# A change to a kernel

A Trainium2 kernel in Tile. Each change is traced through the code before it is run; then its result is given, and at the end why.

## The inputs

From the reference program:

~~~python
D_MODEL = 2048
BATCH = 1
SEQ = 256
DEPTH = 1
CHUNK = 64
D_MIX = D_MODEL
D_LRU = D_MIX // 2
D_POOL = D_MIX - D_LRU
LRU_HEADS = 16
LRU_HEAD_DIM = D_LRU // LRU_HEADS
CONV_WIDTH = 4
LRU_C = 8.0
POOL_WINDOWS = (2, 4, 8, 16)
POOL_GROUPS = len(POOL_WINDOWS)
POOL_GROUP_DIM = D_POOL // POOL_GROUPS
D_FF = ((8 * D_MODEL + 3 * 256 - 1) // (3 * 256)) * 256
N_MOD = 6
EPS = 1e-6
RET_HEADS = 4
RET_HEAD_DIM = 256
RET_WIDTH = RET_HEADS * RET_HEAD_DIM
RET_CHUNK = 128
RET_ROPE_THETA = 10000.0
MOBA_HEADS = 8
MOBA_HEAD_DIM = 128
MOBA_WIDTH = MOBA_HEADS * MOBA_HEAD_DIM
MOBA_BLOCK = 256
MOBA_TOPK = 3
MOBA_Q_CHUNK = 64
ROPE_THETA = 500000.0
ROT_DIM = MOBA_HEAD_DIM // 4
D_FF_2 = 5632
CONV_WIDTH_2 = 3
IN_SIZES = (RET_WIDTH, RET_WIDTH, RET_WIDTH, RET_WIDTH,
            MOBA_WIDTH, MOBA_WIDTH, MOBA_WIDTH,
            D_MODEL, D_MODEL)
IN_TOTAL = sum(IN_SIZES)
_drawn_inputs = setup_inputs
def setup_inputs(seed=0):
    out = dict(first_inputs(seed))
    for name, value in second_inputs(seed + 1).items():
        if name != "x":
            out[name + "_2"] = value
    return out
def setup_inputs(seed=0):
    import zlib
    import numpy as np
    out = dict(_drawn_inputs(seed))
    spreads = {}
    factors = {'g_norm_mix': 3.073,
     'b_conv': 3.804,
     'b_rg_a': 8.0,
     'b_rg_i': 8.0,
     'g_norm_ffn': 3.075,
     'ret_norm_w_2': 3.356,
     'conv_b_2': 8.0}
    for name, (base, spread) in spreads.items():
        noise = np.random.default_rng([zlib.crc32(name.encode()), seed]).standard_normal(out[name].shape)
        drawn = base * np.exp(spread * noise) if base else spread * noise
        out[name] = __import__('jax').numpy.asarray(drawn.astype(out[name].dtype))
    for name, factor in factors.items():
        out[name] = (out[name] * factor).astype(out[name].dtype)
    return out
~~~

## The kernel

This version passes the check below. Parts that the changes do not touch are left out, as marked.

~~~python
import math
from collections import deque
from contextlib import ExitStack
import numpy as np
import concourse.bass as bass
import concourse.tile as tile
from concourse import mybir
from concourse._compat import with_exitstack
P = 128
T = 256
D = 2048
KT = D // P
F = mybir.dt.float32
R = mybir.dt.float32r
AF = mybir.ActivationFunctionType
OP = mybir.AluOpType
EPS = 1e-6
NH = 44
# ... lines 19 to 25 stand in the diff
def _vec_layout():
    n = 0
    for name, cols in (("b_ada", 96), ("g_norm_mix", 16), ("g_norm_ffn", 16), ("g_norm_final", 16),
                       ("attn_norm_w_2", 16), ("ffn_norm_w_2", 16), ("final_norm_w_2", 16),
                       ("w_conv", 32), ("b_conv", 8), ("b_rg_a", 8), ("b_rg_i", 8),
                       ("lru_lambda", 8), ("ls_pool", 8), ("ret_norm_w_2", 8),
                       ("conv_w_2", 264), ("conv_b_2", 88)):
        VEC[name] = (n, cols)
        n += cols
    return n
# ... lines 36 to 47 stand in the diff
        ada.append(SH2 * 16 + k)
    def some_ada(n=1):
# ... lines 50 to 71 stand in the diff
    for part, (h0, h1) in enumerate(PARTS):
        for j in range(h0, h1):
            if j < PROG:
                continue
            w(("w", "gate1", j, col_chunk("w_ffn_gate", j)))
            some_ada()
# ... lines 78 to 84 stand in the diff
    for h in range(8):
        w(("w", "mq", h, col_chunk(W, 32 + h)))
    for h in range(8):
        w(("w", "mk", h, col_chunk(W, 40 + h)))
    for nb in range(2):
        for k0 in range(0, KT, 4):
# ... lines 91 to 100 left out
    for m in range(16 + AHEAD):
# ... lines 102 to 104 left out
        if m >= AHEAD:
            mm = m - AHEAD
            w(("w", "ups", mm, [("w_ret_up_2", k, mm) for k in range(8)] + [("w_moba_up_2", k, mm) for k in range(8)]))
    for m in range(16):
        w(("w", "out2", m, col_chunk("w_out_2", m)))
    for part, (h0, h1) in enumerate(PARTS):
# ... lines 111 to 117 stand in the diff
class Tiles:
    def __init__(self, kern, name, hl):
        self.kern, self.name, self.hl, self.units, self.done = kern, name, hl, {}, set()
        self.per = 2 if hl else 4
    def unit(self, i):
        if i not in self.units:
            shape, dt = ([P, 2, 2 * T], R) if self.hl else ([P, 4, T], F)
            self.units[i] = self.kern.unit(shape, dt, self.name)
        return self.units[i]
    def put(self, k, done=True):
        if done:
            self.done.add(k)
        return self.unit(k // self.per)[:, k % self.per]
    def __getitem__(self, k):
        while k not in self.done:
            self.kern.advance()
        return self.unit(k // self.per)[:, k % self.per]
    def pair(self, k, parts=P):
        self[k], self[k + 1]
        return self.unit(k // self.per)[:parts, k % self.per:k % self.per + 2]
class Kernel:
    def __init__(self, ctx, tc, ins, out):
        self.tc, self.nc, self.ins, self.out = tc, tc.nc, ins, out
        self.plan = make_plan()
        pool = lambda name, bufs, **k: ctx.enter_context(tc.tile_pool(name=name, bufs=bufs, **k))
# ... lines 143 to 152 stand in the diff
        ctx.enter_context(tc.manual_schedule())
        self.banks = [psum.tile([P, 512], F, name=f"bank{i}") for i in range(8)]
# ... lines 155 to 160 stand in the diff
    def tmp(self, n=T, name="tmp"):
        return (self.tmps if n <= T else self.tmps2).tile([P, n], F, tag="tmp", name=name)
    def hl(self, name):
        return Tiles(self, name, True)
    def f32(self, name):
        return Tiles(self, name, False)
# ... lines 167 to 175 stand in the diff
        return b
    def v(self, name, i=None, n=1):
        o, c = VEC[name]
        if i is None:
            return self.vec[:, o:o + c]
        return self.vec[:, o + i:o + i + n]
    def mm(self, out, lhsT, rhs, start, stop):
        self.nc.tensor.matmul(out, lhsT, rhs, start=start, stop=stop, skip_group_check=True)
    def later(self, n, *stages, when=None):
        def run():
            if when is not None and not when():
                self.push(1, run)
                return
            stages[0]()
            if len(stages) > 1:
                self.later(1, *stages[1:])
        self.push(n, run)
# ... lines 193 to 195 left out
    def advance(self):
        assert self.pending
        self.now += 1
        self.run_due()
    def run_due(self):
        while True:
            due = sorted((p for p in self.pending if p[0] <= self.now), key=lambda p: p[:2])
            if not due:
                return
            self.pending = [p for p in self.pending if p[0] > self.now]
            for p in due:
# ... lines 207 to 216 stand in the diff
            t = self.raws.tile([P, D], F, tag="raw", name="raw")
            nc.sync.dma_start(t, self.ins["ada"][self.ada_n])
            self.ada_n += 1
        elif it[0] == "keep":
            t = [self.unit([P, 8, P], name=it[1]) for _ in range(2)]
# ... lines 222 to 224 left out
        else:
            t = self.raws.tile([P, D], F, tag="raw", name="raw")
            nc.sync.dma_start(t, self.ins["ws"][self.w_n])
            self.w_n += 1
        self.loaded[n] = t
    def run(self):
# ... lines 231 to 238 stand in the diff
                raw = self.loaded.pop(n)
                for i in range(2):
# ... lines 241 to 276 stand in the diff
        self.pump()
        getattr(self, "s_" + it[1])(it[2], half, wh, wl, it[3])
    def prod2(self, bank, wh, wl, x, start, stop):
        self.mm(bank, wh, x, start, False)
        self.mm(bank[:, T:], wl, x[:, :T], False, stop)
    def prod3(self, acc, wh, wl, x, start, stop):
        self.mm(acc, wh, x[:, :T], start, False)
        self.mm(acc, wh, x[:, T:], False, False)
        self.mm(acc, wl, x[:, :T], False, stop)
    def col_group(self, X, half, wh, wl, tiles, three, *stages, when=None):
        if half == 0:
            self.cur = self.main_bank()
        b = self.cur
        for s in range(8):
            k = tiles[half * 8 + s][1]
            first, last = half == 0 and s == 0, half == 1 and s == 7
            if three:
                self.prod3(b[:, :T], wh[:, s], wl[:, s], X(k), first, last)
            else:
                self.prod2(b, wh[:, s], wl[:, s], X(k), first, last)
        if half == 1:
# ... lines 298 to 311 stand in the diff
            y = get(False)
            if scale is None:
                nc.scalar.copy(y[:, :T], src())
            else:
                nc.scalar.activation(y[:, :T], src(), AF.Copy, scale=scale)
        def lo():
            y = get(True)
            if scale is None:
                nc.vector.tensor_sub(y[:, T:], src(), y[:, :T].bitcast(F))
            else:
                nc.vector.scalar_tensor_tensor(y[:, T:], src(), scale, y[:, :T].bitcast(F), op0=OP.mult, op1=OP.subtract)
        return hi, lo
    def accumulate(self, acc, sq, first):
        if first:
            self.nc.gpsimd.tensor_copy(acc, sq)
        else:
            self.nc.gpsimd.tensor_add(acc, acc, sq)
    def new_acc(self):
        return self.accs.tile([P, T], F, tag="acc", name="acc")
# ... lines 331 to 335 left out
    def rsqrt_stages(self, src, scale, y, cols=2):
# ... lines 337 to 349 left out
    def spread_stages(self, cols, out):
        nc = self.nc
        st = {}
# ... lines 353 to 356 left out
        def product():
            st["b"] = self.side_bank()
            for j in range(2):
                self.mm(st["b"][:, j * P:(j + 1) * P], self.ones, st["d"][j], j == 0, True)
        def copy():
            nc.scalar.copy(out, st["b"][:, :T])
        return diag, product, copy
    def norm_factor(self, n, acc):
        self.rb_ready = False
        st = {}
        y = self.tin(2, "vy")
        def sums():
            st["s"] = self.token_sums(acc)
        def ready():
            self.rb_ready = True
        one, two = self.rsqrt_stages(lambda: st["s"], 1.0 / D, y)
        diag, product, copy = self.spread_stages(y, self.rb)
        self.later(n, sums, one, lambda: (two(), diag()), product, lambda: (copy(), ready()))
    def has_rb(self):
        return self.rb_ready
    def started(self):
        nc, ins, cs = self.nc, self.ins, self.consts
        self.vec = cs.tile([P, NVEC], F, name="vec")
# ... lines 380 to 387 stand in the diff
        for i in range(2):
# ... lines 389 to 395 stand in the diff
        for c in self.cact:
            nc.scalar.activation(c, c, AF.Silu)
        self.b1 = cs.tile([P, 32], F, name="b1")
        self.gs = cs.tile([P, 16], F, name="gs")
        self.sh = cs.tile([P, 16], F, name="sh")
        self.gt = cs.tile([P, 16], F, name="gt")
# ... lines 402 to 404 left out
        nc.vector.tensor_scalar(self.b1[:, :16], self.v("b_ada", SC1 * 16, 16), 1.0, None, op0=OP.add)
        nc.vector.tensor_scalar(self.b1[:, 16:], self.v("b_ada", SC2 * 16, 16), 1.0, None, op0=OP.add)
        self.X = self.hl("X")
        def squares(k0):
            for k in range(k0, k0 + 8):
                sq = self.tmp()
                nc.scalar.activation(sq, self.x[:, k], AF.Square)
                self.accumulate(self.acc, sq, k == 0)
        def consts():
# ... lines 414 to 416 left out
        self.acc = self.new_acc()
# ... lines 418 to 420 left out
    def log_sigmoid_stages(self):
# ... lines 422 to 438 left out
        def last():
# ... lines 440 to 445 left out
    def ada_done(self, i):
        nc = self.nc
        mod, k = divmod(i, 16)
        if mod in (SH1, SH2):
# ... lines 450 to 453 left out
            sc = SC1 if mod == SH1 else SC2
            o = 0 if mod == SH1 else 16
            g = self.v("g_norm_mix" if mod == SH1 else "g_norm_ffn", k)
            nc.vector.scalar_tensor_tensor(self.gs[:, k:k + 1], self.mod[:, sc * 16 + k:sc * 16 + k + 1],
                                           self.b1[:, o + k:o + k + 1], g, op0=OP.add, op1=OP.mult)
            nc.vector.tensor_add(self.sh[:, k:k + 1], self.mod[:, i:i + 1], self.v("b_ada", i))
            if mod == SH1:
                self.later(1, *self.modulated_stages(k), when=self.has_rb)
        elif k == 15 and mod in (GT1, GT2):
            c = slice(mod * 16, mod * 16 + 16)
            nc.vector.tensor_add(self.gt, self.mod2[:, 0, c], self.mod2[:, 1, c])
            nc.vector.tensor_add(self.gt, self.gt, self.v("b_ada", mod * 16, 16))
    def modulated_stages(self, k):
        nc = self.nc
        X = self.X
        def one():
            t = self.tmp()
            nc.gpsimd.tensor_mul(t, self.x[:, k], self.rb)
            nc.scalar.activation(t, t, AF.Identity, scale=self.gs[:, k:k + 1], bias=self.sh[:, k:k + 1])
            y = X.put(k)
# ... lines 474 to 502 stand in the diff
        while d < w:
            o = bufs[i % 2]
            nc.gpsimd.tensor_add(o[:, :, d:], src[:, :, d:], src[:, :, :T - d])
            nc.gpsimd.tensor_copy(o[:, :, :d], src[:, :, :d])
            src = o
            d *= 2
# ... lines 509 to 515 stand in the diff
        for d in range(2):
            b = self.side_bank()
            for c in range(2):
# ... lines 519 to 538 stand in the diff
            self.mm(b[:, T:], self.w_gates[1][:, t], st["y"], False, True)
        def acts():
            b = st["g"]
            tr, ti, t2 = self.tmp(), self.tmp(), self.tmp()
            nc.scalar.activation(tr, b[:, :T], AF.Tanh, scale=0.5, bias=self.hb[:, t:t + 1])
            nc.scalar.activation(ti, b[:, T:], AF.Tanh, scale=0.5, bias=self.hb[:, 8 + t:9 + t])
            lp, ln = self.l4[:, t:t + 1], self.l4[:, 8 + t:9 + t]
            a = self.la.put(t)
            nc.scalar.activation(a, tr, AF.Exp, scale=lp, bias=lp)
            nc.scalar.activation(t2, tr, AF.Tanh, scale=ln, bias=ln)
# ... lines 549 to 598 stand in the diff
            if k == 0:
                while self.pending:
                    self.advance()
                self.X = self.hl("X")
                self.later(0, *self.modulated_stages(0))
# ... lines 604 to 609 left out
        if k == KT - 1 and half == 1:
            self.hid = self.hl("hid")
            hid = self.hid
            for j in range(PROG):
# ... lines 614 to 617 left out
                def mul(j=j, st=st):
                    nc.vector.tensor_mul(st["g"], self.banks[j][:, T:], st["g"])
                first = (lambda gate=gate, mul=mul: (gate(), mul()),) if j == 0 else (gate, mul)
# ... lines 621 to 623 left out
        hid = self.hid
        return self.split_stages(lambda d: hid.put(j % PARTS[1][0], d), src)
    def s_gate1(self, j, half, wh, wl, tiles):
        if half == 0 and j == PARTS[1][0]:
            self.hid = self.hl("hid")
        st = {}
        def add(b, t):
            self.nc.vector.tensor_add(t, b[:, :T], t)
            st["t"] = t
# ... lines 633 to 637 left out
    def s_up1(self, j, half, wh, wl, tiles):
        st = {}
        def add(b, t):
            self.nc.vector.tensor_add(t, b[:, :T], t)
            self.nc.vector.tensor_mul(t, t, self.sg.pop(j))
            st["t"] = t
        self.col_group(lambda k: self.X[k], half, wh, wl, tiles, False, add, *self.hid_stages(j, lambda: st["t"]),
                       when=lambda: j in self.sg)
    def down(self, half, wh, wl, tiles, part, evac):
        h0, h1 = PARTS[part]
# ... lines 648 to 657 stand in the diff
        def evac(m, b):
            x = self.x[:, m]
            g = self.gt[:, m:m + 1]
# ... lines 661 to 666 stand in the diff
            if m == 0:
                self.accA, self.accB = self.new_acc(), self.new_acc()
                self.X = self.hl("X")
            X = self.X
            hi, lo = self.split_stages(lambda d: X.put(m, d), lambda: x, self.gw[:, m:m + 1])
            def squares():
                hi()
                for acc, sc in ((self.accA, 1.0), (self.accB, self.v("g_norm_final", m))):
                    sq = self.tmp()
# ... lines 676 to 682 left out
    def load_consts2(self):
# ... lines 684 to 687 left out
        self.mask2 = self.consts.tile([P, T], F, name="mask2")
        nc.scalar.dma_start(self.mask2, self.ins["mask2"])
        self.decay = [self.decays[:, T * h:T * h + T] for h in range(4)]
        self.cosr, self.sinr = self.tabs[:, :T], self.tabs[:, T:2 * T]
        self.mcos, self.msin = self.tabs[:32, 2 * T:3 * T], self.tabs[:32, 3 * T:]
    def between(self, n):
        nc = self.nc
        self.rb_ready = False
        st = {}
# ... lines 697 to 715 left out
        def end():
            cc()
            ca()
            nc.vector.tensor_mul(self.cosr, self.cosr, self.rb)
            nc.vector.tensor_mul(self.sinr, self.sinr, self.rb)
            self.rb_ready = True
        def final(k):
# ... lines 723 to 729 stand in the diff
            setattr(self, name, self.f32(name))
        q = getattr(self, name)
        def evac(b, t):
            nc.vector.tensor_add(t, b[:, :T], t)
            nc.vector.tensor_mul(q.put(h), t, self.rb)
            if h % 2:
                self.later(1, *self.moba_rotary(q, h - 1))
        self.col_group(lambda k: self.X[k], half, wh, wl, tiles, False, evac, when=self.has_rb)
    def s_mq(self, *a):
        self.moba_qk("mq", *a)
    def s_mk(self, *a):
# ... lines 741 to 760 stand in the diff
        if half == 0 and k0 == 0:
            self.vb = [self.main_bank(), self.main_bank()]
            if nb == 0:
                setattr(self, name, [self.unit([P, 1024], name=name) for _ in range(2)])
        for kk in range(2):
# ... lines 766 to 768 left out
            for j in range(2):
                xh, xl = x[:, j * P:(j + 1) * P], x[:, T + j * P:T + (j + 1) * P]
                self.mm(self.vb[j], xh, w4h, k == 0, False)
                self.mm(self.vb[j], xh, w4l, False, False)
                self.mm(self.vb[j], xl, w4h, False, k == KT - 1)
        if half == 1 and k0 == KT - 4:
            t = getattr(self, name)
            vb = self.vb
# ... lines 777 to 782 stand in the diff
                if nb == 1 and name == "rv":
                    self.rv_ready = True
            self.later(1, evac)
# ... lines 786 to 790 left out
    def moba_head(self, h):
        nc = self.nc
        st = {}
        scale = 128.0 ** -0.5
        parts = ((0, P), (P, 3 * P))
        def scores():
# ... lines 797 to 800 left out
        def exps():
# ... lines 802 to 812 left out
        def normal():
            rs = self.tin(2, "rs")
            s = st["p"]
            nc.vector.reciprocal(rs, st["sm"])
# ... lines 817 to 827 stand in the diff
            self.mm(b[:, :T], v[0], st["pt"][:, :T], True, False)
            self.mm(b[:, P:T], v[1], st["pt"][:, T:3 * P], False, True)
# ... lines 830 to 836 stand in the diff
            setattr(self, name, self.f32(name))
        q = getattr(self, name)
        def evac(b, tt):
            nc.vector.tensor_add(q.put(t), b[:, :T], tt)
        def rotary():
            if t % 2:
# ... lines 843 to 848 left out
                def rest():
                    nc.vector.tensor_sub(x1, x1, s1)
                    nc.vector.tensor_add(x2, x2, s2)
# ... lines 852 to 861 left out
        st = {}
        def evac(b, tt):
            nc.vector.tensor_add(tt, b[:, :T], tt)
            nc.vector.tensor_mul(tt, tt, self.rb)
            st["t"] = tt
# ... lines 867 to 871 left out
    def ret_head(self, h):
        nc = self.nc
        st = {}
# ... lines 875 to 892 left out
        def squares():
            ss = self.tin(2, "ss")
            for i in range(2):
                sq = self.tmp()
# ... lines 897 to 900 left out
        def scaled():
# ... lines 902 to 906 left out
        def turn():
            b = st["t"] = self.side_bank()
            o = st["o"]
            for i in range(2):
                for d in range(2):
                    nc.tensor.transpose(b[:, d * T + i * P:d * T + (i + 1) * P],
                                        o[:, i * T + d * P:i * T + (d + 1) * P], self.ident)
        def gated():
            for d in range(2):
                i = 2 * h + d
                t = self.tmp()
# ... lines 918 to 924 stand in the diff
        g = getattr(self, name)
        st = {}
        def evac(b, t):
            self.nc.vector.tensor_add(t, b[:, :T], t)
            self.nc.vector.tensor_mul(t, t, self.rb)
            st["t"] = t
# ... lines 931 to 945 left out
        src = self.oret if half == 0 else self.omoba
        for s in range(8):
            self.prod2(b, wh[:, s], wl[:, s], src[s], s == 0, s == 7)
        st = {}
# ... lines 950 to 976 left out
        def add(b):
            nc.vector.tensor_add(x, b[:, :T], x)
            nc.vector.tensor_add(x, b[:, T:], x)
        def square():
            hi()
            sq = self.tmp()
            nc.scalar.activation(sq, x, AF.Square)
            self.accumulate(self.acc, sq, m == 0)
            if m == 15:
                self.norm_factor(1, self.acc)
# ... lines 987 to 1001 left out
        cw = lambda j: self.v("conv_w_2", j * 88 + i)
# ... lines 1003 to 1006 left out
    def s_a2(self, j, half, wh, wl, tiles):
        if half == 0 and j in (0, PARTS[1][0]):
            self.hid = self.hl("hid")
        st = {}
        def conv(b, t):
            st["y"] = self.conv2(b, t, j)
# ... lines 1013 to 1016 left out
    def s_b2(self, j, half, wh, wl, tiles):
        st = {}
        def conv(b, t):
            st["y"] = y = self.conv2(b, t, NH + j)
            self.nc.vector.tensor_mul(y, y, self.sg.pop(j))
        self.col_group(lambda k: self.X[k], half, wh, wl, tiles, False, conv, *self.hid_stages(j, lambda: st["y"]),
                       when=lambda: j in self.sg)
    def s_down2(self, info, half, wh, wl, tiles):
        nc = self.nc
        part = info[0]
        def evac(m, b):
            x = self.x[:, m]
# ... lines 1029 to 1040 stand in the diff
        self.down(half, wh, wl, tiles, part, evac)
    def finish(self):
        nc = self.nc
        for q in range(4):
# ... lines 1045 to 1052 stand in the diff
    Kernel(ctx, tc, ins, out).run()
def constants():
    i = np.arange(T, dtype=np.float64)
    c2 = np.zeros((P, 2048), np.float64)
    j = np.arange(P)[:, None]
# ... lines 1058 to 1066 left out
    ang = (pos[:, None] * f[None, :]).astype(np.float32).T.astype(np.float64)
    c2[0:16, 1536:1792] = c2[16:32, 1536:1792] = np.cos(ang)
    c2[0:16, 1792:], c2[16:32, 1792:] = -np.sin(ang), np.sin(ang)
    m = np.where(np.arange(P)[None, :] <= j, 0.0, -1e30)
    mask2 = np.concatenate([np.zeros((P, P)), m], 1)
# ... lines 1072 to 1082 stand in the diff
    plan = make_plan()
    src = {}
    for n in ("w_in", "w_out", "w_ffn_gate", "w_ffn_up", "w_ffn_down", "w_in_2", "w_ret_up_2", "w_moba_up_2",
              "w_out_2", "w_ffn_up_2", "w_ffn_down_2"):
        src[n] = a[n][0]
# ... lines 1088 to 1092 left out
        src[n] = bd.reshape(8 * P, P)
# ... lines 1094 to 1096 left out
    ada = np.empty((96, P, D), f32)
    iw = ia = 0
    for it in plan:
# ... lines 1100 to 1118 left out
    ins = {n: nc.dram_tensor(n, v.shape, mybir.dt.from_np(v.dtype), kind="ExternalInput").ap() for n, v in arrays.items()}
# ... lines 1120 to 1125 left out
~~~

## The check

Each version is built for the chip and then run in the instruction-level simulator with its race detector on. The run must end, and the outputs must be finite and agree with the reference within bounds. A version can fail by a data race, a semaphore race, a deadlock, NaN or inf, wrong values, a read of memory that it has not written, or a refusal by the build. The simulator fills memory that was never written with NaN and refuses most reads of bytes that still belong to an earlier tile. Tile gives a tile its slot at its first write; tiles of one tag take their slots in the order in which the code first writes them, while other ready work may be reordered; a deadlock over slots is found when the kernel is built. The race detector takes semaphore waits and drains, with what follows from them, as order. Queue order serves between TensorE's matmuls and transposes, except in the row-tile case below; on another engine it does not order a compute instruction's write after an earlier compute instruction's read, whatever the distance. It also counts as data races, when nothing orders them, two engines on one PSUM bank and 32-partition quadrant, reads included; two matmuls from different row tiles of one tiling mode into one bank and quadrant; and two Pool instructions in which different Q7 cores both read or both write the same 16 partitions, the cores being counted from each operand's start partition. A wait on an engine's compute instruction covers its earlier compute instructions. Most reads of SBUF or PSUM bytes last written under another tensor's name are refused, padding included.

## Change 1, to the kernel above

~~~diff
--- before.py
+++ after.py
@@ -19,7 +19,8 @@
 PARTS = ((0, 22), (22, 44))
 PROG = 8
 AHEAD = 3
-POOL_SHARE = {"xp": 3, "xr": 3, "gr": 3, "out1": 3, "prog": 3}
+POOL_ORDER = (3, 2, 1, 0)
+POOL_SHARE = {"mix": 3, "xp": 3, "out1": 3, "prog": 3}
 POOL_WINDOWS = (2, 4, 8, 16)
 SH1, SC1, GT1, SH2, SC2, GT2 = range(6)
 VEC = {}
@@ -36,12 +37,12 @@
 NVEC = _vec_layout()
 def col_chunk(w, m, kts=range(KT)):
     return [(w, k, m) for k in kts]
+def down_tiles(w, h0, h1):
+    first = [(w, k, m) for m in range(2) for k in range(h0, h1 - 2)] + [(w, k, m) for m in range(2) for k in (h1 - 2, h1 - 1)]
+    return first + [(w, k, m) for m in range(2, 16) for k in range(h0, h1)]
 def make_plan():
     plan = []
     w = plan.append
-    for k in range(KT):
-        w(("ada", SC1 * 16 + k))
-        w(("ada", SH1 * 16 + k))
     ada = deque([GT1 * 16 + k for k in range(16)])
     for k in range(KT):
         ada.append(SC2 * 16 + k)
@@ -50,22 +51,27 @@
         for _ in range(n):
             if ada:
                 w(("ada", ada.popleft()))
-    w(("keep", "pool", None, [("w_pool", 4 * g + 2 * c + d, 0) for g in range(4) for c in range(2) for d in range(2)]))
-    for m in range(16, 24):
-        w(("w", "xp", m - 16, col_chunk("w_in", m)))
-        some_ada()
-    w(("keep", "gates", None, [("w_rg_a", t, 0) for t in range(8)] + [("w_rg_i", t, 0) for t in range(8)]))
-    for m in range(0, 8):
-        w(("w", "xr", m, col_chunk("w_in", m)))
-        some_ada()
-    for m in range(8, 16):
-        w(("w", "gr", m - 8, col_chunk("w_in", m)))
-        some_ada()
+    for k in range(KT):
+        w(("ada", SC1 * 16 + k))
+        w(("ada", SH1 * 16 + k))
+        if k == KT - 1:
+            w(("keep", "gates", None, [("w_rg_a", t, 0) for t in range(8)] + [("w_rg_i", t, 0) for t in range(8)]))
+        w(("w", "mix", k, [("w_in", k, m) for m in range(16)]))
+    for i, g in enumerate(POOL_ORDER):
+        for c in range(2):
+            w(("w", "xp", 2 * g + c, col_chunk("w_in", 16 + 2 * g + c)))
+            some_ada()
+        if i == 0:
+            w(("keep", "pool", None, [("w_pool", 4 * g + 2 * c + d, 0) for g in range(4) for c in range(2) for d in range(2)]))
+    late = [8 + 2 * g + c for g in POOL_ORDER for c in range(2)]
     for m in range(16):
-        w(("w", "out1", m, col_chunk("w_out", m, list(range(8, 16)) + list(range(8)))))
+        if m < 2:
+            w(("w", "out1", m, [("w_out", k, j) for j in range(2) for k in (late if m else range(8))]))
+        else:
+            w(("w", "out1", m, col_chunk("w_out", m, list(range(8)) + late)))
         some_ada()
     for k in range(KT):
-        some_ada(2 if k >= KT - len(ada) // 2 else 0)
+        some_ada(len(ada) - 2 * (KT - 1 - k))
         w(("w", "prog", k, [("w_ffn_gate", k, j) for j in range(PROG)] + [("w_ffn_up", k, j) for j in range(PROG)]))
     assert not ada
     ada.extend(GT2 * 16 + k for k in range(16))
@@ -78,7 +84,7 @@
             w(("w", "up1", j, col_chunk("w_ffn_up", j)))
             if j < PROG + 4:
                 some_ada()
-        flat = [("w_ffn_down", k, m) for m in range(16) for k in range(h0, h1)]
+        flat = down_tiles("w_ffn_down", h0, h1)
         for c in range(0, len(flat), 16):
             w(("w", "down1", (part, c), flat[c:c + 16]))
     W = "w_in_2"
@@ -111,7 +117,7 @@
         for j in range(h0, h1):
             w(("w", "a2", j, col_chunk("w_ffn_up_2", j)))
             w(("w", "b2", j, col_chunk("w_ffn_up_2", NH + j)))
-        flat = [("w_ffn_down_2", k, m) for m in range(16) for k in range(h0, h1)]
+        flat = down_tiles("w_ffn_down_2", h0, h1)
         for c in range(0, len(flat), 16):
             w(("w", "down2", (part, c), flat[c:c + 16]))
     return plan
@@ -143,10 +149,10 @@
         self.consts = pool("consts", 1)
         self.raws = pool("raws", 4)
         self.whs = pool("whs", 5)
-        self.wls = pool("wls", 5)
+        self.wls = pool("wls", 4)
         self.unit_pool = pool("units", 24)
         self.tmps = pool("tmps", 8)
-        self.tmps2 = pool("tmps2", 2)
+        self.tmps2 = pool("tmps2", 4)
         self.tiny = pool("tiny", 12)
         self.accs = pool("accs", 2)
         psum = pool("psum", 1, space=bass.MemoryType.PSUM)
@@ -155,6 +161,7 @@
         self.main_i = self.side_i = 0
         self.pending = []
         self.side = deque()
+        self.busy = set()
         self.now = self.order = 0
     def unit(self, shape, dtype=F, name="unit"):
         return self.unit_pool.tile(shape, dtype, tag="unit", name=name)
@@ -167,9 +174,14 @@
     def tin(self, n, name="tin"):
         return self.tiny.tile([P, n], F, tag=f"tiny{n}", name=name)
     def main_bank(self):
-        b = self.banks[self.main_i % 5]
+        i = self.main_i % 5
+        while i in self.busy:
+            self.advance()
+        self.busy.add(i)
         self.main_i += 1
-        return b
+        return self.banks[i]
+    def free(self, *banks):
+        self.busy -= {i for i, b in enumerate(self.banks) if any(b is c for c in banks)}
     def side_bank(self):
         b = self.banks[5 + self.side_i % 3]
         self.side_i += 1
@@ -207,10 +219,19 @@
                 p[2]()
     def pump(self):
         if self.side:
-            self.side.popleft()()
+            for f in self.side.popleft():
+                f()
+    def add_side(self, fns, start=0):
+        for i, f in enumerate(fns):
+            while len(self.side) <= start + i:
+                self.side.append([])
+            self.side[start + i].append(f)
+    def fill(self):
+        while self.next_load < len(self.plan) and self.room:
+            self.load(self.next_load)
+            self.room -= self.plan[self.next_load][0] != "keep"
+            self.next_load += 1
     def load(self, n):
-        if n >= len(self.plan):
-            return
         it = self.plan[n]
         nc = self.nc
         if it[0] == "ada":
@@ -231,8 +252,8 @@
         self.loaded, self.ada_n, self.w_n = {}, 0, 0
         self.started()
         halves = deque()
-        for n in range(4):
-            self.load(n)
+        self.next_load, self.room = 0, 4
+        self.fill()
         self.start_work()
         for n, it in enumerate(self.plan):
             if it[0] == "ada":
@@ -241,36 +262,43 @@
                     h = raw[:, i * 1024:(i + 1) * 1024]
                     self.nc.vector.scalar_tensor_tensor(h, h, 1.0, self.cact[i], op0=OP.mult, op1=OP.mult,
                                                         accum_out=self.mod2[:, i, it[1]:it[1] + 1])
-                self.load(n + 4)
+                self.room += 1
+                self.fill()
                 self.ada_done(it[1])
                 if not halves:
                     self.now += 1
                     self.run_due()
             elif it[0] == "keep":
-                self.load(n + 4)
                 setattr(self, "w_" + it[1], self.loaded.pop(n))
             else:
                 raw = self.loaded.pop(n)
                 for half in range(2):
                     wh = self.whs.tile([P, 8, P], R, tag="wh", name="wh")
-                    wl = self.wls.tile([P, 8, P], R, tag="wl", name="wl")
                     src = raw[:, half * 1024:(half + 1) * 1024]
-                    whf, wlf = (a.rearrange("p a b -> p (a b)") for a in (wh, wl))
-                    self.nc.scalar.copy(whf, src)
-                    self.n_half += 1
-                    pool = it[1] in POOL_SHARE and self.n_half % POOL_SHARE[it[1]] == 0
-                    (self.nc.gpsimd if pool else self.nc.vector).tensor_sub(wlf, src, whf.bitcast(F))
-                    if half == 1:
-                        self.load(n + 4)
-                    halves.append((it, half, wh, wl))
+                    self.nc.scalar.copy(wh.rearrange("p a b -> p (a b)"), src)
+                    halves.append([it, half, wh, src])
+                    if len(halves) > 1:
+                        self.low(halves[-2])
                     if len(halves) > 3:
                         self.consume(*halves.popleft())
+        self.low(halves[-1])
         while halves:
             self.consume(*halves.popleft())
         while self.pending:
             self.advance()
         self.finish()
     n_half = 0
+    def low(self, h):
+        it, half, wh, src = h
+        wl = self.wls.tile([P, 8, P], R, tag="wl", name="wl")
+        self.n_half += 1
+        pool = it[1] in POOL_SHARE and self.n_half % POOL_SHARE[it[1]] == 0
+        (self.nc.gpsimd if pool else self.nc.vector).tensor_sub(wl.rearrange("p a b -> p (a b)"), src,
+                                                                wh.rearrange("p a b -> p (a b)").bitcast(F))
+        if half == 1:
+            self.room += 1
+            self.fill()
+        h[:] = [it, half, wh, wl]
     def consume(self, it, half, wh, wl):
         self.now += 1
         self.run_due()
@@ -298,14 +326,14 @@
             self.evac(b, three, *stages, when=when)
     def evac(self, b, three, *stages, when=None):
         if three:
-            self.later(1, lambda: stages[0](b), *stages[1:], when=when)
+            self.later(1, lambda: (stages[0](b), self.free(b)), *stages[1:], when=when)
         else:
             box = []
             def copy():
                 box.append(self.tmp())
                 self.nc.scalar.copy(box[0], b[:, T:])
             self.later(1, copy)
-            self.later(2, lambda: stages[0](b, box[0]), *stages[1:], when=when)
+            self.later(2, lambda: (stages[0](b, box[0]), self.free(b)), *stages[1:], when=when)
     def split_stages(self, get, src, scale=None):
         nc = self.nc
         def hi():
@@ -380,8 +408,7 @@
         self.mod2 = cs.tile([P, 2, 96], F, name="mod2")
         self.mod = cs.tile([P, 96], F, name="mod")
         self.ones = cs.tile([P, P], F, name="ones")
-        self.idents = cs.tile([P, P + 32], F, name="ident")
-        self.ident, self.ident_swap = self.idents[:, :P], self.idents[:, P:]
+        self.ident = cs.tile([P, P], F, name="ident")
         self.rb = cs.tile([P, T], F, name="rb")
         self.x = cs.tile([P, KT, T], F, name="x")
         self.cact = [self.unit([P, 1024], name="cact") for _ in range(2)]
@@ -389,7 +416,7 @@
             nc.scalar.dma_start(self.cact[i], ins["c"][:, i * 1024:(i + 1) * 1024].to_broadcast([P, 1024]))
         nc.scalar.dma_start(self.vec, ins["vec"])
         nc.scalar.dma_start(self.x, ins["x"])
-        nc.scalar.dma_start(self.idents, ins["ident"])
+        nc.scalar.dma_start(self.ident, ins["ident"])
         nc.gpsimd.memset(self.ones, 1.0)
     def start_work(self):
         nc, cs = self.nc, self.consts
@@ -474,29 +501,51 @@
             nc.scalar.copy(y[:, :T], t)
             nc.gpsimd.tensor_sub(y[:, T:], t, y[:, :T].bitcast(F))
         return (one,)
+    def s_mix(self, k, half, wh, wl, tiles):
+        nc = self.nc
+        for s in range(8):
+            self.prod3(self.banks[s][:, half * T:(half + 1) * T], wh[:, s], wl[:, s], self.X[k],
+                       k == 0 and half == 0, k == KT - 1)
+        if k == KT - 1 and half == 1:
+            self.main_i = 0
+            self.xr, self.gel = self.f32("xr"), self.f32("gel")
+            self.ly, self.la, self.lz = (self.f32(n) for n in ("ly", "la", "lz"))
+            self.ylru, self.ypool = self.hl("ylru"), self.hl("ypool")
+            def out():
+                for t in range(8):
+                    nc.vector.tensor_copy(self.xr.put(t), self.banks[t][:, :T])
+                    nc.scalar.activation(self.gel.put(t), self.banks[t][:, T:], AF.Gelu_apprx_tanh)
+            self.later(1, out)
+            for t in range(8):
+                self.later(2 + t, *self.lru_stages(t))
     def s_xp(self, m, half, wh, wl, tiles):
+        g, c = divmod(m, 2)
+        if c == 0 and half == 0:
+            self.win = [None, None]
         def evac(b):
-            g, c = divmod(m, 2)
-            if m == 0:
-                self.win = [self.unit([P, 2, T], name="win") for _ in range(3)]
-                self.cnt = self.consts.tile([P, 4, 2, 16], F, name="cnt")
-                self.nc.scalar.dma_start(self.cnt, self.ins["cnt"])
-                self.ypool = self.hl("ypool")
+            if c == 0:
+                self.win[0] = self.unit([P, 2, T], name="xp")
+                self.win[1] = self.unit([P, 2, 2, T], name="win")
+                if g == POOL_ORDER[0]:
+                    self.cnt = self.consts.tile([P, 4, 2, 16], F, name="cnt")
+                    self.nc.scalar.dma_start(self.cnt, self.ins["cnt"])
             self.nc.scalar.copy(self.win[0][:, c], b[:, :T])
             if c == 1:
                 st = {}
+                win = list(self.win)
                 def windows():
-                    st["p"] = self.windows(g)
+                    st["p"] = self.windows(g, win)
                 def product():
                     st["b"] = self.pool_out(g, st["p"])
                 outs = [self.split_stages(lambda d, i=i: self.ypool.put(i, d), lambda i=i: st["b"][i % 2][:, :T],
                                           self.v("ls_pool", i)) for i in (2 * g, 2 * g + 1)]
-                self.later(1, windows, product, lambda: [o[0]() for o in outs], lambda: [o[1]() for o in outs])
+                self.later(0, windows)
+                self.later(2, product, lambda: [o[0]() for o in outs], lambda: [o[1]() for o in outs])
         self.col_group(lambda k: self.X[k], half, wh, wl, tiles, True, evac)
-    def windows(self, g):
-        nc = self.nc
-        src = self.win[0]
-        bufs = self.win[1:]
+    def windows(self, g, win):
+        nc = self.nc
+        src = win[0]
+        bufs = [win[1][:, 0], win[1][:, 1]]
         d = 1
         i = 0
         w = POOL_WINDOWS[g]
@@ -509,7 +558,7 @@
             i += 1
         nc.gpsimd.tensor_mul(src[:, :, :16], src[:, :, :16], self.cnt[:, g])
         o = bufs[i % 2]
-        nc.vector.scalar_tensor_tensor(o, src, 1.0 / w, self.win[0], op0=OP.mult, op1=OP.subtract)
+        nc.vector.scalar_tensor_tensor(o, src, 1.0 / w, win[0], op0=OP.mult, op1=OP.subtract)
         return o
     def pool_out(self, g, pooled):
         bs = []
@@ -519,20 +568,16 @@
                 self.mm(b[:, :T], self.w_pool[g // 2][:, 4 * (g % 2) + 2 * c + d], pooled[:, c], c == 0, c == 1)
             bs.append(b)
         return bs
-    def s_xr(self, t, half, wh, wl, tiles):
-        nc = self.nc
-        def evac(b):
-            if t == 0:
-                self.ly, self.la, self.lz, self.lu, self.lh = (self.f32(n) for n in ("ly", "la", "lz", "lu", "lh"))
-            y = self.ly.put(t)
+    def lru_stages(self, t):
+        nc = self.nc
+        st = {}
+        def conv():
+            y, x = self.ly.put(t), self.xr[t]
             cw = lambda j: self.v("w_conv", j * 8 + t)
-            nc.scalar.activation(y, b[:, :T], AF.Identity, scale=cw(3), bias=self.v("b_conv", t))
-            st["b"], st["y"] = b, y
-        def conv():
-            b, y = st["b"], st["y"]
+            nc.vector.tensor_scalar(y, x, cw(3), self.v("b_conv", t), op0=OP.mult, op1=OP.add)
             for j, s in ((2, 1), (1, 2), (0, 3)):
-                nc.vector.scalar_tensor_tensor(y[:, s:], b[:, :T - s], self.v("w_conv", j * 8 + t), y[:, s:],
-                                               op0=OP.mult, op1=OP.add)
+                nc.vector.scalar_tensor_tensor(y[:, s:], x[:, :T - s], cw(j), y[:, s:], op0=OP.mult, op1=OP.add)
+            st["y"] = y
         def product():
             b = st["g"] = self.side_bank()
             self.mm(b[:, :T], self.w_gates[0][:, t], st["y"], True, True)
@@ -549,50 +594,51 @@
             nc.scalar.activation(self.lz.put(t), a, AF.Square)
             st["ti"], st["t2"] = ti, t2
         def rest():
-            z = self.lz[t]
+            z, y = self.lz[t], st["y"]
             nc.vector.scalar_tensor_tensor(z, z, 1.0, st["t2"], op0=OP.add, op1=OP.mult)
-            nc.vector.scalar_tensor_tensor(self.lu.put(t), st["ti"], 1.0, st["y"], op0=OP.add, op1=OP.mult)
+            nc.vector.scalar_tensor_tensor(y, st["ti"], 1.0, y, op0=OP.add, op1=OP.mult)
             if t == 7:
-                self.later(1, self.lru_sqrt)
-        st = {}
-        self.col_group(lambda k: self.X[k], half, wh, wl, tiles, True, evac, conv, product, acts, rest)
-    def lru_sqrt(self):
-        nc = self.nc
-        for q in range(2):
-            z = self.lz.unit(q)
-            nc.scalar.activation(z, z, AF.Sqrt, scale=0.25)
+                self.later(1, *self.lru_end())
+        return conv, product, acts, rest
+    def lru_end(self):
+        nc = self.nc
+        def sqrt():
+            for q in range(2):
+                z = self.lz.unit(q)
+                nc.scalar.activation(z, z, AF.Sqrt, scale=0.25)
         def scan(t):
-            u = self.lu[t]
-            nc.vector.tensor_mul(u, u, self.lz[t])
-            nc.vector.tensor_tensor_scan(self.lh.put(t), self.la[t], u, 0.0, op0=OP.mult, op1=OP.add)
-        self.side.extend((lambda t=t: scan(t)) for t in range(8))
-    def s_gr(self, t, half, wh, wl, tiles):
-        nc = self.nc
-        def evac(b):
-            if t == 0:
-                self.gel = self.f32("gel")
-                self.ylru = self.hl("ylru")
-                self.acc = self.new_acc()
-            nc.scalar.activation(self.gel.put(t), b[:, :T], AF.Gelu_apprx_tanh)
-            if t >= 4:
-                for i in (2 * t - 8, 2 * t - 7):
-                    def mul(i=i):
-                        g = self.gel[i]
-                        nc.vector.tensor_mul(g, g, self.lh[i])
-                    self.later(1, mul, *self.split_stages(lambda d, i=i: self.ylru.put(i, d), lambda i=i: self.gel[i]))
-        self.col_group(lambda k: self.X[k], half, wh, wl, tiles, True, evac)
+            u, z, g = self.ly[t], self.lz[t], self.gel[t]
+            nc.vector.tensor_mul(u, u, z)
+            nc.vector.tensor_tensor_scan(z, self.la[t], u, 0.0, op0=OP.mult, op1=OP.add)
+            nc.vector.tensor_mul(g, g, z)
+            self.later(1, *self.split_stages(lambda d: self.ylru.put(t, d), lambda: g))
+        return (sqrt,) + tuple(lambda q=q: (scan(2 * q), scan(2 * q + 1)) for q in range(4))
     def s_out1(self, m, half, wh, wl, tiles):
         nc = self.nc
-        x = self.x[:, m]
-        def evac(b):
-            nc.vector.scalar_tensor_tensor(x, b[:, :T], self.gt[:, m:m + 1], x, op0=OP.mult, op1=OP.add)
-        def square():
-            sq = self.tmp()
-            nc.scalar.activation(sq, x, AF.Square)
-            self.accumulate(self.acc, sq, m == 0)
-            if m == 15:
-                self.norm_factor(1, self.acc)
-        self.col_group(lambda k: (self.ypool if k >= 8 else self.ylru)[k % 8], half, wh, wl, tiles, True, evac, square)
+        if m == 0 and half == 0:
+            self.acc = self.new_acc()
+        def evac(m, b):
+            x = self.x[:, m]
+            def add():
+                nc.vector.scalar_tensor_tensor(x, b[:, :T], self.gt[:, m:m + 1], x, op0=OP.mult, op1=OP.add)
+                self.free(b)
+            def square():
+                sq = self.tmp()
+                nc.scalar.activation(sq, x, AF.Square)
+                self.accumulate(self.acc, sq, m == 0)
+                if m == 15:
+                    self.norm_factor(1, self.acc)
+            self.later(1, add, square)
+        first, last = 0, 8 + 2 * POOL_ORDER[-1] + 1
+        for s in range(8):
+            _, k, j = tiles[half * 8 + s]
+            if k == first:
+                self.ob[j] = self.main_bank()
+            y = (self.ypool if k >= 8 else self.ylru)[k % 8]
+            self.prod3(self.ob[j][:, :T], wh[:, s], wl[:, s], y, k == first, k == last)
+            if k == last:
+                evac(j, self.ob.pop(j))
+    ob = {}
     def s_prog(self, k, half, wh, wl, tiles):
         nc = self.nc
         if half == 0:
@@ -648,10 +694,10 @@
         for s in range(8):
             _, k, m = tiles[half * 8 + s]
             if k == h0:
-                self.cur = self.main_bank()
-            self.prod2(self.cur, wh[:, s], wl[:, s], self.hid[k - h0], k == h0, k == h1 - 1)
+                self.ob[m] = self.main_bank()
+            self.prod2(self.ob[m], wh[:, s], wl[:, s], self.hid[k - h0], k == h0, k == h1 - 1)
             if k == h1 - 1:
-                evac(m, self.cur)
+                evac(m, self.ob.pop(m))
     def s_down1(self, info, half, wh, wl, tiles):
         nc = self.nc
         part = info[0]
@@ -661,6 +707,7 @@
             def add():
                 nc.vector.scalar_tensor_tensor(x, b[:, :T], g, x, op0=OP.mult, op1=OP.add)
                 nc.vector.scalar_tensor_tensor(x, b[:, T:], g, x, op0=OP.mult, op1=OP.add)
+                self.free(b)
             if part == 0:
                 self.later(1, add)
                 return
@@ -723,7 +770,7 @@
             x = self.x[:, k]
             nc.vector.scalar_tensor_tensor(x, x, self.v("g_norm_final", k), self.ra, op0=OP.mult, op1=OP.mult)
         self.later(n, sums, a1, mid, both, lambda: (pc(), pa()), end,
-                   lambda: self.side.extend((lambda k=k: final(k)) for k in range(KT)))
+                   lambda: self.add_side([lambda k=k: final(k) for k in range(KT)]))
     def moba_qk(self, name, h, half, wh, wl, tiles):
         nc = self.nc
         if h == 0 and half == 0:
@@ -741,20 +788,16 @@
         self.moba_qk("mk", *a)
     def moba_rotary(self, q, h):
         nc = self.nc
-        st = {}
-        def product():
-            st["b"] = self.side_bank()
-            self.mm(st["b"][:32], self.ident_swap, q.pair(h), True, True)
-        def rest():
+        def turn():
             s = self.tmp(2 * T, name="sw")
             sv = s[:32].rearrange("p (a b) -> p a b", a=2)
-            bv = st["b"][:32].rearrange("p (a b) -> p a b", a=2)
             qv = q.pair(h, 32)
             cb = lambda a: a[:, None, :].to_broadcast([32, 2, T])
-            nc.vector.tensor_mul(sv, bv, cb(self.msin))
+            nc.vector.stream_shuffle(sv, qv, [(i + 16) % 32 for i in range(32)])
+            nc.vector.tensor_mul(sv, sv, cb(self.msin))
             nc.vector.tensor_mul(qv, qv, cb(self.mcos))
             nc.vector.tensor_add(qv, qv, sv)
-        return product, rest
+        return (turn,)
     def tok_major(self, name, info, half, wh, wl, tiles):
         nc = self.nc
         nb, k0 = info
@@ -777,6 +820,7 @@
             def evac():
                 for j in range(2):
                     nc.scalar.activation(t[j][:, 512 * nb:512 * nb + 512], vb[j], AF.Copy, scale=self.rc[:, j:j + 1])
+                self.free(*vb)
                 if nb == 1 and name == "mv":
                     for h in range(8):
                         self.moba_head(h)
@@ -817,11 +861,12 @@
             for i, (c0, c1) in enumerate(parts):
                 nc.vector.tensor_scalar(s[:, c0:c1], s[:, c0:c1], rs[:, i:i + 1], None, op0=OP.mult)
         def turn():
-            b = self.side_bank()
+            b = st["t"] = self.side_bank()
             for i in range(3):
                 nc.tensor.transpose(b[:, i * P:(i + 1) * P], st["p"][:, i * P:(i + 1) * P], self.ident)
+        def copy():
             st["pt"] = self.tmp(2 * T, name="pt")
-            nc.scalar.copy(st["pt"][:, :3 * P], b[:, :3 * P])
+            nc.scalar.copy(st["pt"][:, :3 * P], st["t"][:, :3 * P])
         def values():
             b = st["o"] = self.side_bank()
             v = [a[:, h * P:(h + 1) * P] for a in self.mv]
@@ -830,7 +875,7 @@
             if h == 0:
                 self.omoba = self.hl("omoba")
             self.later(1, *self.split_stages(lambda d: self.omoba.put(h, d), lambda: st["o"][:, :T]))
-        self.side.extend((scores, exps, lambda: (normal(), turn()), values))
+        self.add_side((scores, exps, normal, turn, copy, values), 3 * h)
     def ret_qk(self, name, t, half, wh, wl, tiles):
         nc = self.nc
         if t == 0 and half == 0:
@@ -918,7 +963,7 @@
                 nc.vector.scalar_tensor_tensor(t, st["t"][:, d * T:(d + 1) * T], self.v("ret_norm_w_2", i), self.rg[i],
                                                op0=OP.mult, op1=OP.mult)
                 self.later(1, *self.split_stages(lambda d, i=i: self.oret.put(i, d), lambda t=t: t))
-        self.side.extend((scores, decay, values, squares, scaled, turn, gated))
+        self.add_side((scores, decay, values, squares, scaled, turn, gated))
     def gate2(self, name, m, half, wh, wl, tiles):
         if m == 0 and half == 0:
             setattr(self, name, self.f32(name))
@@ -1029,12 +1074,14 @@
             def add():
                 nc.vector.tensor_add(x, b[:, :T], x)
                 nc.vector.tensor_add(x, b[:, T:], x)
+                self.free(b)
             def square():
                 if m == 0:
                     self.acc = self.new_acc()
                 sq = self.tmp()
                 nc.scalar.activation(sq, x, AF.Square)
                 self.accumulate(self.acc, sq, m == 0)
+                nc.scalar.activation(x, x, AF.Copy, scale=self.v("final_norm_w_2", m))
                 if m == 15:
                     self.norm_factor(1, self.acc)
             self.later(1, add, *((square,) if part else ()))
@@ -1045,8 +1092,7 @@
             o = self.unit([P, 4, T], name="o")
             for k in range(4):
                 m = 4 * q + k
-                nc.vector.scalar_tensor_tensor(o[:, k], self.x[:, m], self.v("final_norm_w_2", m), self.rb,
-                                               op0=OP.mult, op1=OP.mult)
+                (nc.gpsimd if k == 3 else nc.vector).tensor_mul(o[:, k], self.x[:, m], self.rb)
             nc.sync.dma_start(self.out[:, 4 * q:4 * q + 4], o)
 @with_exitstack
 def build(ctx: ExitStack, tc, ins, out):
@@ -1072,11 +1118,8 @@
     cnt = np.ones((P, 4, 2, 16))
     for g, w in enumerate(POOL_WINDOWS):
         cnt[:, g] = w / np.minimum(np.arange(1, 17), w)
-    swap = np.zeros((P, 32))
-    for p in range(32):
-        swap[(p + 16) % 32, p] = 1.0
     f32 = lambda a: np.ascontiguousarray(a, dtype=np.float32)
-    return {"c2": f32(c2), "mask2": f32(mask2), "cnt": f32(cnt), "ident": f32(np.concatenate([np.eye(P), swap], 1))}
+    return {"c2": f32(c2), "mask2": f32(mask2), "cnt": f32(cnt), "ident": f32(np.eye(P))}
 def lay_out(inputs):
     a = {k: np.asarray(v) for k, v in inputs.items()}
     f32 = np.float32
~~~

### Trace

1. Hunks in order.
 - `POOL_ORDER`, `POOL_SHARE`: the order of the pool groups, and which low halves go to Pool.
 - `down_tiles` and plan: `w_in` columns 0..15 become k-major `mix` items; pool groups run 3,2,1,0; `out1` is reordered.
 - Pools: wls 5→4, tmps2 2→4.
 - `busy`/`free` for main banks 0..4; `add_side`; `fill`/`room` for raws; `low` runs one half late.
 - `ident` loses the swap columns.
 - `s_mix`: all 8 banks; `out` and `lru_stages` queued with `later`.
 - `s_xp`/`windows`: units `xp` and `win` per group; product two steps later.
 - `lru_stages`, `lru_end`: in-place reuse of ly, lz, gel.
 - `s_out1`, `down`: banks in `ob`.
 - `moba_rotary`: stream_shuffle. Side stages restaggered. `final_norm_w_2` is folded into x; `finish` partly on Pool.

2. Space: wls gives back 4 x 1024 = 4096 bytes, tmps2 takes 2 x 512 x 4 = 4096, ident shrinks by 128. Closed.

3. Raws. `room` starts at 4; each non-keep load takes one, each `ada` or second `low` returns one. After a `mix` item its raw is held until the next half is pushed, so three can be ahead. An `ada` precedes each keep, and an earlier `self.fill()` loads the keep before it is popped. Closed.

4. wh/wl. Step j copies half j, lows j-1, consumes j-3. The slot wl[j-1] needs is that of wl[j-5], consumed at step j-2. wh[j] needs wh[j-5], likewise consumed at j-2. No cycle from 4 and 5 slots.

5. `s_mix` flags. k=0, half 0 starts each bank s in columns 0..255. Half 1 has start False on columns 256..511. Is that sound? The Trainium skill (PSUM page) says `first_mm` clears the bits over the whole bank and a later matmul overwrites where the bit is clear. Later k accumulate. Closed. Banks 5..7 may hold the norm factor first, but `self.X[k]` is evaluated before the first `prod3`, X needs `has_rb`, and rb is copied out by then. Closed.

6. The clock after the mix. Let `mix` 15 half 1 be consumed at time N. It does `self.later(1, out)` and `self.later(2 + t, *self.lru_stages(t))`. `later` runs the first stage at its time and each further stage one step on.
 - `out`: N+1, ahead of the xp matmul into bank 0 issued in that consume.
 - conv t: N+2+t; product t: N+3+t; acts t: N+4+t; rest t: N+5+t.
 - t=0 product is at N+3, t=4 at N+7, t=7 at N+10.

7. The pool group beside it. Consumes: xp6 half 0 at N+1, half 1 at N+2, xp7 half 0 at N+3, half 1 at N+4. No `advance` intervenes: X is complete and banks 0 and 1 are not busy. The evac of xp7 is at N+5; `self.later(0, windows)` runs there; `self.later(2, product, ...)` gives `pool_out` at N+7, the hi copies at N+8 and the lo subtractions at N+9.

8. Do side banks survive that long? `b = self.banks[5 + self.side_i % 3]` has no busy check; only main banks gained one.
 - Allocations before: t0 at N+3 (5+x), t1, t2, t3 (back to 5+x at N+6).
 - At N+7 pool product and product t4 take three between them. Pool product was pushed at N+5 and t4 at N+6, so by push order the pool takes the next two, call them A and B, and t4 takes C.
 - At N+8 product t5 takes A. `self.mm(b[:, :T], self.w_gates[0][:, t], st["y"], True, True)` starts A afresh over the same columns `pool_out` filled.
 - At N+9 product t6 takes B.

9. Are A and B read by then? hi and lo read `st["b"][i % 2][:, :T]`. lo for A is issued at N+9, after t5 wrote A at N+8: lost whatever the order inside a step. At N+8, conv5 ran at N+7 with the oldest push, so product t5 is queued before hi, and hi reads t5's gate product too. For B, t6 is pushed by conv6 at N+8 before hi pushes lo, so lo reads t6.
 The push lines are left out. If t4 instead came first, t4 has A, pool B and C, and t5 takes A again; then t6 takes B at N+9, still ahead of lo by conv6's early push. B is lost in either case.

10. What results? hi + lo equals the last source times `ls_pool`, since lo is `src*scale - hi`. Tiles 6 and 7 of `ypool` become scaled gate pre-activations of heads t5 and t6 in place of pooled products. Tile orders each read after the write issued before it, so no race is raised; the bytes are written and finite, and the bank is one tile, so no stale-owner refusal. Other groups: pool product of g=2 is at N+11, after t7 at N+10, so they escape. The size of `ls_pool` is not in the printed lines; the error scales with it.

11. Units, 24 slots. At N+8: cact 2, X 8, gates 2, pool 2, xr 1, gel 2, ly 2, la 1, lz 1, xp 1 = 22; ypool, la, lz bring 25. The last one waits for conv7 on VectorE at N+9, which needs no new unit and does not read it; the `low` before it reads a wh copied earlier. At N+9 `win` of g=2 again makes 25 and waits for product t7, whose PE predecessors use lows issued earlier. Stalls, with no cycle found in the printed lines.

12. Other places.
 - `out1`: first k=0, last 8+0+1=9, and `late` ends in 8,9. Closed.
 - `down_tiles`: m=0 and 1 open two banks in `ob`, each started at h0 and stopped at h1-1. Closed.
 - `moba`: turn h, scores h+1, values h alternate over three banks, each read within two steps. Closed.
 - `stream_shuffle` with (i+16)%32 equals the old swap; its operands start at partition 0 in SBUF. Closed.
 - `finish`: x is scaled after `Square` reads it; Pool touches SBUF only. Closed.

13. The decisive fault is the side-bank reuse of steps 8 to 10, fixed by issue order and independent of the schedule. A slot deadlock is only a possibility, and a tiny `ls_pool` could hide the error. The forecast is finite but wrong values.

Verdict before the run: it gives wrong values (chance of passing: 17 in 100).

### Result

The version read memory that it had not written, or went out of bounds.

~~~text
RuntimeError: Attempt to read data for sbuf tensor gt_123 (id: 22) accessed memory that's uninitialized
~~~

## Trying a fix

The message names `gt`, written only by `ada_done` at k == 15 of GT1 or GT2. The old plan called `some_ada()` 24 times before `out1`; the new one calls it 8 times, once per `xp`. GT1's last item then follows the eighth `out1` item, while `out1`'s first `add` already reads `self.gt`. Two per `xp` restore 16. Moved plan lines broke one more counting. Side banks: steps 8 to 10 hold; also, pool's two banks at N+7 push product t4 onto t3's bank before acts t3 reads it. One bank, with hi and lo in one stage, clears both. Main banks: 40 claims became 8 + 16 = 24, residue 4; as a precaution the patch resets `main_i` before `gate1`.

~~~diff
--- before.py
+++ after.py
@@ -61,5 +61,5 @@
         for c in range(2):
             w(("w", "xp", 2 * g + c, col_chunk("w_in", 16 + 2 * g + c)))
-            some_ada()
+            some_ada(2)
         if i == 0:
             w(("keep", "pool", None, [("w_pool", 4 * g + 2 * c + d, 0) for g in range(4) for c in range(2) for d in range(2)]))
@@ -538,8 +538,8 @@
                 def product():
                     st["b"] = self.pool_out(g, st["p"])
-                outs = [self.split_stages(lambda d, i=i: self.ypool.put(i, d), lambda i=i: st["b"][i % 2][:, :T],
+                outs = [self.split_stages(lambda d, i=i: self.ypool.put(i, d), lambda i=i: st["b"][:, i % 2 * T:(i % 2 + 1) * T],
                                           self.v("ls_pool", i)) for i in (2 * g, 2 * g + 1)]
                 self.later(0, windows)
-                self.later(2, product, lambda: [o[0]() for o in outs], lambda: [o[1]() for o in outs])
+                self.later(2, product, lambda: ([o[0]() for o in outs], [o[1]() for o in outs]))
         self.col_group(lambda k: self.X[k], half, wh, wl, tiles, True, evac)
     def windows(self, g, win):
@@ -562,11 +562,10 @@
         return o
     def pool_out(self, g, pooled):
-        bs = []
+        b = self.side_bank()
         for d in range(2):
-            b = self.side_bank()
             for c in range(2):
-                self.mm(b[:, :T], self.w_pool[g // 2][:, 4 * (g % 2) + 2 * c + d], pooled[:, c], c == 0, c == 1)
-            bs.append(b)
-        return bs
+                self.mm(b[:, d * T:(d + 1) * T], self.w_pool[g // 2][:, 4 * (g % 2) + 2 * c + d], pooled[:, c],
+                        d == 0 and c == 0, c == 1)
+        return b
     def lru_stages(self, t):
         nc = self.nc
@@ -657,4 +656,5 @@
             self.hid = self.hl("hid")
             hid = self.hid
+            self.main_i = 0
             for j in range(PROG):
                 st = {}
~~~

All 16 GT1 items precede `out1`; of 48 items 16 remain for `prog`, taken two each from k = 8, so the assert holds. With t3 in side bank 0, pool takes 1, t4 2, t5 0, and t6 takes 1 only at N+9, after both reads at N+8. Both column halves of one bank use a single start. No new units or space. The remaining risk is another hidden reuse, chiefly in the side stages of the retention heads, whose lines are partly left out. Chance of passing: 66 in 100.

The patched version passed the check.

The pass bears out the late first write of `gt` and cures it: 16 `GT1` items precede `out1`. It was not run on a chip. The one-bank `pool_out` with `hi` and `lo` in one stage, and `self.main_i = 0`, were never tested alone; the reset guesses at left-out lines of `s_prog`, and t3's order at the left-out push lines. "Moved plan lines" is only part of the side-bank fault: it also needs the stage delays, which start one head of `lru_stages` in every step beside the pool product. Given up: the separate `lo` step and eight gate items spread over `out1`.

## Why change 1 failed

The rule comes from the message: most reads of SBUF never written are refused, this operand of `add` among them. One write, at the 16th entry of the `ada` queue, fills all 16 columns. The passing kernel gave one entry per `xp`, `xr` and `gr` item, so that write came after the eighth `xr` item, before the first `gr` item and well before `out1`; `mix` items carry no `some_ada()`. At the first `add`, 8 + 3 = 11 entries are done, and Tile can order that read after no write. A chip would be harmed as well: the code multiplies by leftover SBUF bytes.

The trace in hindsight. Step 12 closed `out1` on `first k=0` and 9 as last, and looked at the start and stop of the `prod3` accumulation alone. It took for granted that an operand of `add` was already written. Step 1 noted the plan's reordering, but no step recounted `some_ada()`.

Step 13 therefore ranked the side banks as decisive. Steps 6 to 9 recount correctly from the printed delays, but that fault is only likely real: values are compared once a run ends, and this one stopped at `gt`. The patched version removes it together with the late write, so no run shows it by itself.

To carry over. When a change moves or drops plan items that carried side work such as `some_ada()`, recount when each value so produced is first written against its first reader, above all where one write waits for the last index.
